# A change to a kernel

A Trainium2 kernel in raw Bass. Each change is traced through the code before it is run; then its result is given, and at the end why.

## The inputs

From the reference program:

~~~python
D_MODEL = 1024
BATCH = 1
SEQ = 256
DEPTH = 2
POOL_WINDOWS = (2, 4, 8, 16)
POOL_GROUPS = len(POOL_WINDOWS)
POOL_GROUP_DIM = D_MODEL // POOL_GROUPS
POOL_WIDTH = POOL_GROUPS * POOL_GROUP_DIM
ATTN_GROUPS = ((128, 1), (512, 4), (2048, 16))
HEADS_PER_GROUP = 4
N_HEADS = HEADS_PER_GROUP * len(ATTN_GROUPS)
HEAD_DIM = D_MODEL // 8
ATTN_WIDTH = N_HEADS * HEAD_DIM
ATTN_OUT = HEADS_PER_GROUP * HEAD_DIM
Q_BLOCK = 64
NEG_INF = -1e30
N_BUCKETS = 32
MAX_DISTANCE = 1024
D_FF = ((8 * D_MODEL // 3 + 255) // 256) * 256
CONV_WIDTH = 3
EPS = 1e-6
SPLITS = [int(s) for s in np.cumsum([POOL_WIDTH, ATTN_WIDTH, ATTN_WIDTH, ATTN_WIDTH, D_MODEL])]
IN_WIDTH = POOL_WIDTH + 3 * ATTN_WIDTH + 2 * D_MODEL
DEPTH_2 = 1
GRID_W = 64
CTX_LEN = 256
HEAD_DIM_2 = D_MODEL // 16
A_HEADS = 4
B_HEADS = 4
C_HEADS = 8
A_WIDTH = A_HEADS * HEAD_DIM_2
B_WIDTH = B_HEADS * HEAD_DIM_2
C_WIDTH = C_HEADS * HEAD_DIM_2
MIX_WIDTH = A_WIDTH + B_WIDTH + C_WIDTH
HGRN_CHUNK = 16
def setup_inputs(seed=0):
    out = dict(first_inputs(seed))
    for name, value in second_inputs(seed + 1).items():
        if name != "x":
            out[name + "_2"] = value
    return out
def setup_inputs(seed=0):
    import zlib
    import numpy as np
    out = dict(_drawn_inputs(seed))
    spreads = {}
    factors = {'pool_scale': 3.872,
     'norm1': 3.139,
     'conv_b': 17.528,
     'rel_bias': 2.947,
     'norm1_gain_2': 7.641,
     'norm2_gain_2': 36.6,
     'b_ada_2': 2.704,
     'hgrn_gn_gain_2': 64.0,
     'rwkv_w_up_2': 32.208,
     'rwkv_a0_2': 8.0,
     'rwkv_kk_scale_2': 64.0,
     'rwkv_k_a_2': 8.0,
     'rwkv_ln_gain_2': 64.0,
     'rwkv_ln_bias_2': 64.0,
     'na_q_gain_2': 64.0,
     'na_k_gain_2': 64.0,
     'na_rpb_2': 64.0,
     'b_router_group_2': 51.848,
     'b_router_expert_2': 64.0,
     'norm2': 5.626,
     'ctx_2': 3.043,
     'c_ctx_2': 4.304,
     'rwkv_w0_2': 8.0}
    for name, (base, spread) in spreads.items():
        noise = np.random.default_rng([zlib.crc32(name.encode()), seed]).standard_normal(out[name].shape)
        drawn = base * np.exp(spread * noise) if base else spread * noise
        out[name] = jnp.asarray(drawn.astype(out[name].dtype))
    for name, factor in factors.items():
        out[name] = (out[name] * factor).astype(out[name].dtype)
    return out
~~~

## The kernel

This version passes the check below. Parts that the changes do not touch are left out, as marked.

~~~python
from contextlib import ExitStack
import numpy as np
import concourse.bass as bass
from concourse import mybir
F32 = mybir.dt.float32
U32 = mybir.dt.uint32
ALU = mybir.AluOpType
ACT = mybir.ActivationFunctionType
AX_X = mybir.AxisListType.X
P = 128
D = 1024
KT = D // P
S = 256
ST = S // P
# ... lines 15 to 37 left out
    jobs = [("x1", j, "dve") for j in range(4)]
# ... lines 39 to 145 left out
N_EXP, PER_GROUP, MG, D_EXP = 32, 8, 4, 512
QUAD = 4
SLOTS_E = P // QUAD
TURNS = N_EXP // QUAD
TURN_BLOCKS = 3 * QUAD
# ... lines 151 to 232 left out
def second_plan():
    both = ("act", "dve")
    jobs = [("vec", 0, "dve")]
# ... lines 236 to 264 left out
            if 1 <= g < 17:
                jobs.append(("nt", g - 1, "act"))
            if g >= 2:
                jobs.append(("no", g - 2, "dve"))
        elif step == "group":
            jobs += group_jobs(*g)
    jobs += [("mt", j, "act") for j in range(3)]
    jobs += [("rc", 0, "dve")]
    jobs += [("st", i, "dve") for i in range(1, 7)]
    jobs += [("sa", j, "dve") for j in range(2)]
# ... lines 275 to 281 stand in the diff
assert len(JOB2) == len(JOBS2)
EMPTIED2 = {}
_count = {"act": 0, "dve": 0}
for _name, _j, _e in JOBS2:
    _count[_e] += 1
    EMPTIED2[(_name, _j)] = (_e, _count[_e])
def second_banks():
    order = [job[:2] for job in JOBS2 if job[0] != "wout"]
    for j, after in enumerate((("st", 3), ("st", 4), ("gg", 0), ("gg", 0))):
        order.insert(order.index(after) + 1 + (j == 3), ("wout", j))
# ... lines 292 to 304 left out
def second_constants():
# ... lines 306 to 326 left out
    pos = np.arange(S)
    inv = (np.float32(10000.0) ** (-np.arange(16, dtype=np.float32) / 16)).astype(np.float32)
    ang = np.concatenate([(pos // GRID_W).astype(np.float32)[:, None] * inv,
                          (pos % GRID_W).astype(np.float32)[:, None] * inv], axis=1)
# ... lines 331 to 344 left out
        pair = (s // (2 * b) == t // (2 * b)) & (s // b != t // b)
# ... lines 346 to 349 left out
    moe[:, P:2 * P] = 1.0
    moe[:, 2 * P:2 * P + S // SLOTS_E] = SLOTS_E * np.arange(S // SLOTS_E)
    moe[:, 2 * P + S // SLOTS_E:] = np.arange(SLOTS_E)
    return {"c2_base": base, "c2_attn": attn, "c2_levels": hg, "c2_moe": moe}
class Area:
    pass
class Chain:
    def __init__(self, eng, sem):
        self.eng, self.sem, self.base, self.n = eng, sem, 0, 0
    def __call__(self, ins):
# ... lines 360 to 366 stand in the diff
        def sb(name, shape, dt=F32):
            return ctx.enter_context(nc.sbuf_tensor(name, shape, dt))
        def sem(name):
            return ctx.enter_context(nc.semaphore(name))
        def rounded_views(*pieces):
            with ExitStack() as over:
                return [over.enter_context(nc.sbuf_tensor(name, shape, F32R if name[:3] != "gap" else F32))
                        for name, shape in pieces]
        F32R = mybir.dt.float32r
        [w_low] = rounded_views(("w_low", [P, SLOTS, BLOCK]))
# ... lines 377 to 380 left out
        ident = sb("ident", [P, P])
# ... lines 382 to 435 left out
        bank = [ctx.enter_context(nc.psum_tensor(f"bank{i}", [P, 512], F32)) for i in range(4)]
        ps_s = ctx.enter_context(nc.psum_tensor("ps_s", [P, 1024], F32))
        ps_t = ctx.enter_context(nc.psum_tensor("ps_t", [P, 1024], F32))
# ... lines 439 to 631 left out
        gsel, ge, gmx = part(ST, MG), part(ST, MG), part(ST)
        esel, eg, ee, emx = part(ST, MG, PER_GROUP), part(ST, PER_GROUP), part(ST, PER_GROUP), part(ST)
        sel1, sel2, m2, order = part(ST, PER_GROUP), part(ST, PER_GROUP), part(ST), part(PER_GROUP)
        sel = part(ST, N_EXP)
        over = part(S // SLOTS_E)
        most, sweeps_f = part(1), part(1)
        moe_c = part(2 * P + S // SLOTS_E)
        earlier, all_ones, sweep_from = moe_c[:, 0:P], moe_c[:, P:2 * P], moe_c[:, 2 * P:]
# ... lines 640 to 647 left out
        comb, posm = part(ST, N_EXP + QUAD), part(ST, N_EXP + QUAD)
        sweeps_i = part(1).bitcast(mybir.dt.int32)
        slot_no = part(SLOTS_E)
        pcol, ccol = part(ST, QUAD), part(ST, QUAD)
        pick, put = part(ST, P), part(ST, P)
# ... lines 653 to 657 left out
        banks8 = [b[:, :] for b in bank] + [ps_s[:, 0:512], ps_s[:, 512:1024], ps_t[:, 0:512], ps_t[:, 512:1024]]
        vec_in, early_in, base_in, late_in, mod_in = sem("vec_in"), sem("early_in"), sem("base_in"), sem("late_in"), sem("mod_in")
        rpb_in, rpb_out, nhank_in, moe_c_in, stored = sem("rpb_in"), sem("rpb_out"), sem("nhank_in"), sem("moe_c_in"), sem("stored")
        full2, moe_full, moe_used = sem("full2"), sem("moe_full"), sem("moe_used")
# ... lines 662 to 667 left out
        gexp_out, moe_sg, r3_ready = sem("gexp_out"), sem("moe_sg"), sem("r3_ready")
        xg_act, hidT_ready, rc_ready = sem("xg_act"), sem("hidT_ready"), sem("rc_ready")
        dve_emptied2 = sem("dve_emptied2")
        lb_ready, ms2, hn_ready = sem("lb_ready"), sem("ms2"), sem("hn_ready")
        ctx_ready, xs2_ready, mul_ready = sem("ctx_ready"), sem("xs2_ready"), sem("mul_ready")
        kc_ready, ksum_ready, xp_ready, lev_f = sem("kc_ready"), sem("ksum_ready"), sem("xp_ready"), sem("lev_f")
        hms_ready, mixa_ready = sem("hms_ready"), sem("mixa_ready")
        qk_turned, nneg_ready = sem("qk_turned"), sem("nneg_ready")
        reset_ready, kksq_ready, kn_ready, exp_in, group_ready = sem("reset_ready"), sem("kksq_ready"), sem("kn_ready"), sem("exp_in"), sem("group_ready")
        m0_done, mt_ready, state_ready = sem("m0_done"), sem("mt_ready"), sem("state_ready")
# ... lines 678 to 684 stand in the diff
        def wait_full2(eng, job):
            eng.wait_ge(full2, JOB2[job] + 1)
        def wait_emptied2(eng, job):
            who, n = EMPTIED2[job]
            eng.wait_ge(act_emptied2 if who == "act" else dve_emptied2, n)
        def wait_block2(eng, n):
            eng.wait_ge(loaded[SLOT2[n]], 16 * (NB1 // SLOTS + TURN2[n]))
        def expert_slot(m):
            return EXPERT_ORDER[m % SLOTS_X]
        def expert_block(m):
# ... lines 695 to 703 left out
        def turn(sw_, pair, odd, n, of):
            return sw_ * (TURNS * of) + pair * (2 * of) + (odd * of + n)
        def dispatched(sw_, pair, odd):
            return sw_ * TURNS + pair * 2 + (odd + 1)
# ... lines 708 to 718 left out
        def _(sp):
# ... lines 720 to 742 left out
            def flat(name, off, n, m):
                return bass.AP(tensor=d[name].tensor, offset=off, ap=[[m, n], [1, m]])
            def spread(name, off, n, parts=P):
                return bass.AP(tensor=d[name].tensor, offset=off, ap=[[0, parts], [1, n]])
            def mod_at(part_of, c, ap):
                at_ = (part_of // 2) * P * 512 + (part_of % 2) * 2 * SLOTS_E * 512 + c * 512
                return bass.AP(tensor=mod_dram.tensor, offset=at_, ap=ap)
            def bias_of_set(i):
                if i:
                    sp.wait_ge(mod_out, 16 * i)
                sp.dma_start(ada_sum, bass.AP(tensor=d["b_ada_2"].tensor, offset=ADA_COLS * i,
# ... lines 754 to 757 left out
            def early_load(j):
# ... lines 759 to 777 left out
                elif j == 4:
                    sp.dma_start(ctxb[:, :, :], d["ctx_2"][0].rearrange("(t p) n -> p t n", p=P)).then_inc(early_in, 16)
                    sp.dma_start(normf, spread("norm_f", 0, D)).then_inc(early_in, 16)
                    sp.dma_start(gain2, bass.AP(tensor=d["norm2_gain_2"].tensor, offset=0, ap=[[KT, P], [1, KT]]))\
# ... lines 782 to 789 left out
                elif j == 6:
                    sp.wait_ge(rpb_in, 16)
                    sp.dma_start(rpb_dram, rstage[:, :, :]).then_inc(rpb_out, 16)
                    for hd in range(2):
                        for dst, name in ((lng, "rwkv_ln_gain_2"), (lnb, "rwkv_ln_bias_2")):
                            sp.dma_start(dst[64 * hd:64 * hd + 64, :, :],
                                         bass.AP(tensor=d[name].tensor, offset=64 * hd, ap=[[0, 64], [P, 2], [1, 64]]))\
# ... lines 797 to 816 left out
            def gain_row(l, name):
                sp.dma_start(grow, bass.AP(tensor=d[name].tensor, offset=l * D, ap=[[0, P], [1, D]])).then_inc(gain_in, 16)
            for t in range(ST):
                sp.dma_start(h[:, t, :], d["x"][0, t * P:(t + 1) * P, :]).then_inc(h_in[t], 16)
            for n, (l, name, j) in enumerate(BLOCKS1):
# ... lines 822 to 837 left out
                if n == SLOTS - 1:
# ... lines 839 to 841 left out
                    sp.dma_start(inv[:, :, :], d["c_inv"].unsqueeze(0).broadcast_to([P, 4, S])).then_inc(inv_in, 16)
# ... lines 843 to 848 left out
                    for c, vec in enumerate(("c_2", "c_ctx_2")):
                        sp.dma_start(craw[:, c, :], bass.AP(tensor=d[vec].tensor, offset=0, ap=[[KT, P], [1, KT]]))\
# ... lines 851 to 854 left out
                if (l, name, j) == (0, "k", 1):
                    sp.wait_ge(tab_out, 16)
                    sp.dma_start(bias[:, :, :], bass.AP(tensor=tab_dram.tensor, offset=0,
# ... lines 858 to 874 left out
            for n in range(len(BLOCKS2)):
# ... lines 876 to 884 left out
                if n == 2:
                    sp.wait_ge(rpb_out, 16)
                    for q in range(2):
                        for r in range(6):
                            src = bass.AP(tensor=rpb_dram.tensor, offset=(1 - q + r) * P,
# ... lines 890 to 892 left out
            def load_pair(sw_, pair):
                for odd in range(2):
                    for b in range(TURN_BLOCKS):
                        m = odd * TURN_BLOCKS + b
                        which, c = b // QUAD, b % QUAD
                        s = expert_slot(m)
                        k = (2, 2, 1)[which]
                        src = gates_d[which][bass.ds(pair * (2 * QUAD) + odd * QUAD, QUAD)].rearrange("u (p k) n -> p u k n", p=P)
                        sp.wait_ge(moe_used, used_by(sw_, pair, m - SLOTS_X + 1))
                        sp.dma_start(expert_block(m).rearrange("p (u k n) -> p u k n", u=QUAD, k=k),
# ... lines 903 to 918 left out
        def _(pe):
# ... lines 920 to 922 left out
            def bias_table():
# ... lines 924 to 929 left out
                for l in range(DEPTH):
                    mm = pe.transpose(ps_s[:, 512 + l * VEC_ROWS:512 + (l + 1) * VEC_ROWS], rows[0:VEC_ROWS, l, :],
                                      ident[0:VEC_ROWS, 0:VEC_ROWS])
# ... lines 933 to 946 left out
            for l in range(DEPTH):
# ... lines 948 to 952 left out
                def x_job(name, j):
# ... lines 954 to 956 left out
                    for kk in range(4):
# ... lines 958 to 961 left out
                        else:
                            mm = pe.transpose(b[:, kk * P:(kk + 1) * P], xn[:, t, k * P:(k + 1) * P], ident[:, :])
                    mm.then_inc(bank_full, 1)
                def split_rows(name, j, xh, xl, tokens_out=False, low_ready=None, x_parts=None):
# ... lines 966 to 973 left out
                    for k in range(last + 1):
# ... lines 975 to 980 left out
                        for m, (ww, xx) in enumerate(((high, xh), (high, xl), (low, xh))):
                            for i in range(2):
                                part_of = slice(i * P, (i + 1) * P)
                                left, right = (xx[:, k, part_of], ww[:, k, :]) if tokens_out else \
                                    (ww[:, k, part_of], xx[:, k, :])
                                mm = pe.matmul(b[:, i * S:(i + 1) * S], left, right, start=k == 0 and m == 0 and i == 0,
                                               stop=k == last and m == 2, skip_group_check=True)
# ... lines 988 to 1007 left out
                def turn_probs(i):
# ... lines 1009 to 1011 left out
                    for k in range(NG * ST):
                        mm = pe.transpose(ps_t[:, k * P:(k + 1) * P], logit[:, i % 2, k * P:(k + 1) * P], ident[:, :])
# ... lines 1014 to 1081 left out
                for i in range(N_DOWN):
                    if l == DEPTH - 1 and i == 3:
                        wait_emptied(pe, l, ("up", FT - 1))
                        pe.wait_ge(vec_in, 16 * N_VEC2_DMA)
                        pe.transpose(bank2("vec", 0)[:, 0:N_VEC2], vrows[0:N_VEC2, :], ident[0:N_VEC2, 0:N_VEC2]).then_inc(full2, 1)
# ... lines 1087 to 1102 left out
            def fill(name, j):
                n = JOB2[(name, j)]
                assert n == done2[0], (name, j, JOBS2[done2[0]])
                done2[0] += 1
                return open_bank(name, j)
# ... lines 1108 to 1111 left out
            def mix_out(j, ks, last):
# ... lines 1113 to 1120 left out
                for k in ks:
                    mm = pe.matmul(b[:, :], mixT[:, k, t * P:(t + 1) * P], w2(B_WOUT + half)[:, k, :],
                                   start=not last and k == ks[0], stop=last and k == ks[-1], skip_group_check=True)
# ... lines 1124 to 1148 left out
            def turn4(name, j, src):
                b = fill(name, j)
                for kk_ in range(2):
                    for t in range(ST):
                        mm = pe.transpose(b[:, kk_ * S + t * P:kk_ * S + t * P + P], src(2 * j + kk_, t), ident[:, :])
                mm.then_inc(full2, 1)
            def heads64(b, chunks, lhs, rhs, start=True, stop=True, out=None, skip=False):
                for c in chunks:
                    for hd in range(2):
                        q = slice(64 * hd, 64 * hd + 64)
                        o = c if out is None else out(c)
                        mm = pe.matmul(b[q, 64 * o:64 * o + 64], lhs(q, c), rhs(q, c), start=start, stop=stop,
                                       skip_group_check=skip)
# ... lines 1162 to 1171 left out
            def level(name, j, par, parts):
                b = fill(name, j)
                q = slice(64 * par, 64 * par + 64)
# ... lines 1175 to 1178 left out
            idn = lambda q, c: ident[q, q]
# ... lines 1180 to 1182 left out
            def group_step(stage, g):
                dr, pr = g // 2, g % 2
                w = work[pr]
                if stage == "gates":
                    q = slice(64 * dr, 64 * dr + 64)
# ... lines 1188 to 1220 left out
                elif stage == "Psi":
                    wait_emptied2(pe, ("H", g))
                    b = fill("PS", g)
                    for c in every:
                        for hd in range(2):
                            q = slice(64 * hd, 64 * hd + 64)
# ... lines 1227 to 1244 left out
            def near(i):
                if i < 16:
                    hd, t = i // 2, i % 2
                    q = slice(64 * (hd % 2), 64 * (hd % 2) + 64)
# ... lines 1249 to 1251 left out
                if 1 <= i < 17:
                    b = fill("nt", i - 1)
                    pe.wait_ge(nprob_ready, i)
                    for k in range(4):
                        mm = pe.transpose(b[:, k * P:(k + 1) * P], nL[:, (i - 1) % 2, k * P:(k + 1) * P], ident[:, :])
# ... lines 1257 to 1265 left out
            for step, g in MIXER_STEPS:
                if step == "proj":
                    project(*g)
                elif step == "carry":
                    pe.wait_ge(kc_ready, 2)
                    for dr in range(2):
                        b = fill("kcT", dr)
                        for t in range(ST):
                            for pr in range(2):
                                mm = pe.transpose(b[:, t * A_W + pr * P:t * A_W + (pr + 1) * P],
                                                  Kd[:, dr, pr, t * P:(t + 1) * P], ident[:, :])
# ... lines 1277 to 1301 left out
                elif step == "hsum":
# ... lines 1303 to 1307 left out
                    for t in range(ST):
                        b = fill("ho", t)
                        for pr in range(2):
                            for dr in range(2):
                                pe.matmul(b[:, pr * P:(pr + 1) * P], Qd[:, dr, pr, t * P:(t + 1) * P], hst[:, dr, pr, :],
                                          start=dr == 0, stop=False, skip_group_check=True)
                            for hd in (2 * pr, 2 * pr + 1):
                                o = b[:, hd * 64:hd * 64 + 64]
                                pe.matmul(o, AT[:, hd % 2, t, pr, :], ai[:, t, hd * 64:hd * 64 + 64], start=False, stop=False,
                                          skip_group_check=True)
                                mm = pe.matmul(o, ATx[:, hd % 2, 1 - t, pr, :], ai[:, 1 - t, hd * 64:hd * 64 + 64],
                                               start=False, stop=True, skip_group_check=True)
# ... lines 1320 to 1380 left out
            for i in range(1, 7):
                b = fill("st", i)
                for g in range(4):
                    c = step_chunks(i)[g // 2]
                    for hd in range(2):
                        q = slice(64 * hd, 64 * hd + 64)
# ... lines 1387 to 1393 left out
            for dr in range(2):
                b = fill("sa", dr)
                for pr in range(2):
                    g = 2 * dr + pr
                    for c in lat:
                        i = 4 + (c if dr == 0 else 3 - c)
                        for hd in range(2):
                            q = slice(64 * hd, 64 * hd + 64)
# ... lines 1402 to 1406 left out
            for pr in range(2):
                for c in lat:
                    for hd in range(2):
                        q = slice(64 * hd, 64 * hd + 64)
# ... lines 1411 to 1420 left out
            for pr in range(2):
                for c in lat:
                    for hd in range(2):
                        q = slice(64 * hd, 64 * hd + 64)
# ... lines 1425 to 1429 left out
            for pr in range(2):
                for c in lat:
                    for hd in range(2):
                        q = slice(64 * hd, 64 * hd + 64)
# ... lines 1434 to 1443 left out
            def turn_h(j):
# ... lines 1445 to 1447 left out
                for kk in range(4):
                    k = 4 * half + kk
                    mm = pe.transpose(b[:, kk * P:(kk + 1) * P], h[:, t, k * P:(k + 1) * P], ident[:, :])
                mm.then_inc(full2, 1)
            def route(b, j):
                half, t = j // 2, j % 2
                wait_emptied2(pe, ("hx", j))
                for kk in range(4):
                    k = 4 * half + kk
                    mm = pe.matmul(b[:, t * 36:(t + 1) * 36], h2T[:, k, t * P:(t + 1) * P], wr[:, k, :],
                                   start=j == 0 and kk == 0, stop=half == 1 and kk == 3, skip_group_check=True)
                return mm
            mix_out(0, (2, 3), True)
            mix_out(1, (2, 3), True)
            turn_h(0)
            mix_out(2, (2, 3), True)
            turn_h(1)
            mix_out(3, (2, 3), True)
# ... lines 1466 to 1492 stand in the diff
                        for t in range(ST):
                            mm = pe.matmul(banks8[j][:, i * P:(i + 1) * P], xs[:, t, k * P:(k + 1) * P], pick[:, t, :],
# ... lines 1495 to 1507 stand in the diff
                        for u in range(QUAD):
                            q = slice(SLOTS_E * u, SLOTS_E * (u + 1))
                            mm = pe.matmul(banks8[2 + which][q, :], xg[:, k, q], ww[:, u, k % 2, :], start=k == 0,
                                           stop=k == KT - 1)
                    mm.then_inc(moe_used, 1)
                pe.wait_ge(moe_hid, turn(sw_, pair, odd, 1, 1))
                for k in range(D_EXP // P):
                    mm = pe.transpose(banks8[4][:, k * P:(k + 1) * P], hid[:, k::D_EXP // P], ident[:, :])
                mm.then_inc(moe_full, 1)
                pe.wait_ge(hidT_ready, turn(sw_, pair, odd, 1, 1))
                for k in range(D_EXP // P):
                    m = m0 + 2 * QUAD + k
                    pe.wait_ge(loaded[expert_slot(m)], expert_loads(sw_, pair, m))
                    ww = expert_block(m).rearrange("p (u n) -> p u n", u=QUAD)
                    for half in range(2):
                        for u in range(QUAD):
                            q = slice(SLOTS_E * u, SLOTS_E * (u + 1))
                            mm = pe.matmul(banks8[5 + half][q, :], hidT[:, k, q], ww[:, u, half * 512:(half + 1) * 512],
                                           start=k == 0, stop=k == D_EXP // P - 1)
                    mm.then_inc(moe_used, 1)
                for j in range(4):
                    half, t = j // 2, j % 2
                    if t == 0:
                        pe.wait_ge(yg_dve, turn(sw_, pair, odd, half + 1, 2))
                    pe.matmul(banks8[BACK[j]], putT[:, t, :], yg[:, half * 512:(half + 1) * 512], start=True, stop=True)\
                        .then_inc(moe_full, 1)
            pe.wait_ge(rt_done, 1)
            sweeps = pe.value_load(sweeps_i[0:1, 0:1], min_val=1, max_val=S // SLOTS_E)
            with pe.Fori(0, sweeps) as sw_:
                with pe.Fori(0, TURNS // 2) as pair:
                    for odd in range(2):
                        expert_turn(sw_, pair, odd)
        @block.scalar
        def _(act_eng):
            a = act_eng
            a.dma_start(grow[0:1, :], bass.AP(tensor=d["norm1"].tensor, offset=0, ap=[[0, 1], [1, D]])).then_inc(gain_in, 16)
            a.dma_start(ident[:, :], d["c_ident"]).then_inc(ident_in, 16)
# ... lines 1545 to 1555 left out
            def first_part(k):
                c = slice(4 * k, 4 * k + 4)
# ... lines 1558 to 1570 left out
            for l in range(DEPTH):
# ... lines 1572 to 1594 left out
                else:
                    for j in range(4):
                        t, half = j // 2, j % 2
                        c = slice(half * 512, (half + 1) * 512)
# ... lines 1599 to 1649 left out
                for j in range(4):
# ... lines 1651 to 1654 left out
                    for t in range(ST):
                        c = slice(j * HALF, (j + 1) * HALF)
# ... lines 1657 to 1698 left out
            for j in range(4):
                t, c = j // 2, slice((j % 2) * 512, (j % 2 + 1) * 512)
# ... lines 1701 to 1707 left out
            def full_bank(job):
                wait_full2(a, job)
                return bank2(*job)
            def x2_evac(name, dst, w, mul, add):
                for j in (0, 2):
                    b = full_bank((name, j))
# ... lines 1714 to 1718 left out
            def take(job, dst, func=ACT.Copy, scale=1.0, n=512, split=None):
                b = full_bank(job)[:, 0:n]
# ... lines 1721 to 1726 left out
            def project(name, j):
                if name == "aq":
                    take((name, j), aq[:, :, :], split=2)
                elif name in ("ff", "fb"):
                    f, kx = (fF, kF) if name == "ff" else (fB, kB)
                    b = full_bank((name, j))
# ... lines 1733 to 1740 left out
                elif name == "b":
                    b = full_bank((name, j))
# ... lines 1743 to 1757 left out
            def group_step(stage, g):
                dr, pr = g // 2, g % 2
                w = work[pr]
                if stage == "gates":
                    for name, dst, vec in (("wz", w.sw, "rwkv_w0_2"), ("az", w.aa, "rwkv_a0_2")):
                        c = VEC2[vec][0] + g
                        b = full_bank((name, g))
# ... lines 1765 to 1784 left out
                elif stage == "H":
                    b = full_bank(("H", g))
# ... lines 1787 to 1868 left out
            def expert_turn(sw_, pair, odd):
                m0 = odd * TURN_BLOCKS
                a.wait_ge(moe_full, turn(sw_, pair, odd, 1, 8))
# ... lines 1872 to 1875 left out
                a.wait_ge(moe_full, turn(sw_, pair, odd, 3, 8))
                a.activation(putT[:, :, :].rearrange("p t s -> p (t s)"), banks8[7][:, 0:ST * P], ACT.Copy)
                a.wait_ge(moe_used, used_by(sw_, pair, m0 + QUAD))
                a.activation(sg, banks8[2], ACT.Silu).then_inc(moe_sg, 1)
                a.wait_ge(moe_full, turn(sw_, pair, odd, 4, 8))
                a.activation(hidT[:, :, :].rearrange("p k s -> p (k s)"), banks8[4], ACT.Copy).then_inc(hidT_ready, 1)
# ... lines 1882 to 1888 left out
        def _(v):
# ... lines 1890 to 1905 left out
            def second_vectors():
                wait_full2(v, ("vec", 0))
                v.tensor_copy(cols2, bank2("vec", 0)[:, 0:N_VEC2]).then_inc(dve_emptied2, 1)
# ... lines 1909 to 2157 left out
            def full_bank(job):
                wait_full2(v, job)
                return bank2(*job)
            def x2_evac(name, dst, mul, add):
                for j in (1, 3):
# ... lines 2163 to 2166 left out
                    ins.then_inc(dve_emptied2, 1)
# ... lines 2168 to 2179 left out
            def shift(j):
                b = full_bank(("b", j))
# ... lines 2182 to 2193 left out
                ins.then_inc(dve_emptied2, 1)
            def level_f(n):
# ... lines 2196 to 2201 left out
                if n <= len(LEVELS):
# ... lines 2203 to 2205 left out
                    for r in range(2):
                        shape = [P, S // (2 * bw), bw]
                        chain(v.tensor_tensor(x[:, r, :, 0, :], x[:, r, :, 0, :],
                                              ip[:, r, :, 1, bw - 1:bw].broadcast_to(shape), ALU.mult))
                        chain(v.tensor_tensor(ip[:, r, :, 1, :], ip[:, r, :, 1, :],
                                              ip[:, r, :, 0, bw - 1:bw].broadcast_to(shape), ALU.mult))
            at3 = [AT[:, par, :, :, :].rearrange("p t r s -> p (t r) s") for par in range(2)]
            def near(i):
                if i < 16:
                    hd, t = i // 2, i % 2
                    o = 64 + 3 * (i % 4)
                    b = full_bank(("ns", i))
# ... lines 2218 to 2224 left out
                    v.tensor_scalar(L[:, S:T2], b[:, S:T2], H2 ** -0.5, None, ALU.mult).then_inc(dve_emptied2, 1)
                    wait_emptied2(v, ("ns", i))
                    chain(v.tensor_reduce(st[:, o + 2:o + 3], L, AX_X, ALU.max))
                    v.tensor_scalar(st[:, o:o + 1], st[:, o + 2:o + 3], -1.0, None, ALU.mult).then_inc(nneg_ready, 1)
                if i >= 2:
# ... lines 2230 to 2233 left out
                    b = full_bank(("no", i - 2))
                    v.tensor_scalar(mixtok[:, t, A_W + 64 * hd:A_W + 64 * hd + 64], b[:, 0:64], st[:, o + 2:o + 3], None,
                                    ALU.mult).then_inc(dve_emptied2, 1)
            def mask(m, dr, n=NCH):
                return rw_mask[:, 9 * dr + m:9 * dr + m + 1, :].broadcast_to([P, n, 64])
            def b3(job):
                return full_bank(job).rearrange("p (c t) -> p c t", t=64)
            idb = id64.unsqueeze(1).broadcast_to([P, NCH, 64])
            def group_step(stage, g):
                dr, pr = g // 2, g % 2
                w = work[pr]
                if stage == "gates":
# ... lines 2246 to 2255 left out
                    v.tensor_tensor(w.kapt[:, :, :], cc3, cc3[:, :, e:e + 1].broadcast_to([P, NCH, CH]), ALU.subtract)\
# ... lines 2257 to 2277 left out
                elif stage == "products":
                    v.tensor_tensor(w.LT[:, :, :], b3(("LT", g)), mask(0, dr), ALU.mult).then_inc(dve_emptied2, 1)
# ... lines 2280 to 2284 left out
                    v.tensor_tensor(w.X[:, :, :], idb, w.X[:, :, :], ALU.subtract).then_inc(dve_emptied2, 1)
                    wait_emptied2(v, ("L1", g))
                    v.tensor_tensor(w.MT[:, :, :], w.LT[:, :, :], mask(3, dr), ALU.mult).then_inc(mt_ready, 1)
                    v.tensor_tensor(w.M2T[:, :, :], b3(("M2T", g)), mask(0, dr), ALU.mult).then_inc(dve_emptied2, 1)
                    v.tensor_tensor(NN[:, g, :, :, :].rearrange("p a c t -> p (a c) t"), b3(("NN", g)), mask(1, dr), ALU.mult)\
                        .then_inc(dve_emptied2, 1)
                elif stage == "H":
                    chain(v.tensor_tensor(PhiT[:, g, :, :], idb, w.dend.unsqueeze(2).broadcast_to([P, NCH, 64]), ALU.mult))
                    v.tensor_tensor(PhiT[:, g, :, :], PhiT[:, g, :, :], b3(("PH", g)), ALU.subtract)\
                        .then_inc(dve_emptied2, 1)
# ... lines 2295 to 2299 left out
                elif stage[0] == "X":
                    n = int(stage[-1])
                    if n < 5:
                        v.tensor_tensor(w.X[:, :, :], w.X[:, :, :], b3(("XU", 8 * g + n)), ALU.subtract)\
                            .then_inc(dve_emptied2, 1)
                    v.tensor_tensor(w.XT[:, :, :], w.XT[:, :, :], b3(("XTU", 8 * g + n)), ALU.subtract)\
                        .then_inc(dve_emptied2, 1)
# ... lines 2307 to 2309 left out
            for step, g in MIXER_STEPS:
                if step == "proj" and g[0] == "b":
                    shift(g[1])
                elif step == "carry":
# ... lines 2314 to 2334 left out
                    for j in range(2):
                        b = full_bank(("hs", j))
                        v.tensor_tensor(hst[:, j, :, :], b[:, 0:A_W].rearrange("p (r m) -> p r m", r=2),
                                        ones_blk.unsqueeze(1).broadcast_to([P, 2, P]), ALU.mult).then_inc(dve_emptied2, 1)
                elif step == "diag":
                    for par in range(2):
                        b = full_bank(("diag", par))
                        v.tensor_copy(at3[par], b.rearrange("p (h s) -> p h s", h=4)).then_inc(dve_emptied2, 1)
                    wait_emptied2(v, ("diag", 1))
                elif step == "level":
                    level_f(g + 1)
                    for j in range(4):
# ... lines 2347 to 2349 left out
                        b = full_bank(("lev", 4 * g + j))
                        v.copy_predicated(at3[par], hg_mask[:, 2 * g + dr:2 * g + dr + 1, :].broadcast_to([P, 4, P]),
                                          b.rearrange("p (h s) -> p h s", h=4)).then_inc(dve_emptied2, 1)
                elif step == "cross":
                    level_f(len(LEVELS) + 1)
                elif step == "hout":
                    v.wait_ge(hsq_ready, 1)
                    chain(v.tensor_reduce(st[:, 32:40], hsq[:, :, :].rearrange("p t (h d) -> p (t h) d", d=64), AX_X, ALU.add))
# ... lines 2358 to 2361 left out
                    chain(v.tensor_tensor(hv, hv, st[:, 32:40].unsqueeze(2).broadcast_to([P, 8, 64]), ALU.mult))
                    chain(v.tensor_tensor(ho[:, :, :], ho[:, :, :], hgain.unsqueeze(1).broadcast_to([P, ST, A_W]), ALU.mult))
                    v.tensor_tensor(mixtok[:, :, 0:A_W], ho[:, :, :], ag[:, :, :], ALU.mult).then_inc(mixa_ready, 1)
                    v.wait_ge(mixa_ready, 1)
                elif step == "window":
                    b = full_bank(("nb", g))
                    v.tensor_tensor(nbias[:, g, :, :], b[:, 0:384].rearrange("p (r c) -> p r c", r=6),
                                    win.unsqueeze(1).broadcast_to([P, 6, 64]), ALU.add).then_inc(dve_emptied2, 1)
                elif step == "qsum":
                    for j, dst in enumerate((nst[0:8, 0, :], nst[0:8, 1:3, :].rearrange("p a s -> p (a s)"))):
                        b = full_bank(("qs", j))
                        v.tensor_scalar(dst, b[0:8, 0:S * (j + 1)], 1.0 / 64, EPS, ALU.mult, ALU.add).then_inc(dve_emptied2, 1)
# ... lines 2374 to 2380 left out
                elif step == "qnorm":
                    v.wait_ge(nroot_ready, 1)
                    v.reciprocal(nst[0:8, :, :], nst[0:8, :, :]).then_inc(nrec_ready, 1)
                    for j in range(6):
                        x = cq[:, 2 * j:2 * j + 2, :].rearrange("p a s -> p (a s)") if j < 2 else ck[:, j - 2, :]
                        v.scalar_tensor_tensor(x, x, col("na_q_gain_2" if j < 2 else "na_k_gain_2", 0), full_bank(("qn", j)),
                                               ALU.mult, ALU.mult).then_inc(dve_emptied2, 1)
                    wait_emptied2(v, ("qn", 5))
                elif step == "rope":
                    x = (cq, cq, ck, ck)[g][:, 2 * (g % 2):2 * (g % 2) + 2, 0:S]
                    tr = nrot[:, 0:2, :]
                    b = full_bank(("rope", g)).rearrange("p (i s) -> p i s", i=2)
                    chain(v.tensor_tensor(tr, b, sin.unsqueeze(1).broadcast_to([P, 2, S]), ALU.mult))
                    chain(v.tensor_tensor(x, x, cos.unsqueeze(1).broadcast_to([P, 2, S]), ALU.mult))
                    v.tensor_tensor(x, x, tr, ALU.add).then_inc(dve_emptied2, 1)
# ... lines 2396 to 2398 left out
                elif step == "knorm":
                    for pr in range(2):
                        v.tensor_scalar(kk_sq[pr], full_bank(("kn", pr)), 1e-24, None, ALU.max).then_inc(dve_emptied2, 1)
# ... lines 2402 to 2409 left out
                elif step == "bstart":
                    v.memset(ones, 1.0)
                    wrs = work[0].tmp2[:, 0:KT * 36].rearrange("p (k n) -> p k n", k=KT)
                    chain(v.tensor_tensor(wrs, wr[:, :, :], col("mod_moe", 0, 8).unsqueeze(2).broadcast_to([P, KT, 36]), ALU.mult))
                    chain(v.tensor_reduce(wr_sum, wrs.rearrange("p k n -> p n k"), AX_X, ALU.add))
                    v.tensor_tensor(wr[:, :, :], wr[:, :, :], mul_rt.unsqueeze(2).broadcast_to([P, KT, 36]), ALU.mult)\
# ... lines 2416 to 2428 left out
            v.tensor_tensor(rbias[:, 0:36], full_bank(("rc", 0))[:, 0:36], rbias[:, 0:36], ALU.add).then_inc(dve_emptied2, 1)
# ... lines 2430 to 2437 left out
            for i in range(1, 7):
                b = full_bank(("st", i))[:, 0:256].rearrange("p (g t) -> p g t", g=4)
# ... lines 2440 to 2445 left out
                ins.then_inc(dve_emptied2, 1)
            for dr in range(2):
                v.tensor_tensor(nSA[:, 2 * dr:2 * dr + 2, :, :], Hn[:, 2 * dr:2 * dr + 2, :, :],
                                full_bank(("sa", dr)).rearrange("p (g c t) -> p g c t", g=2, c=LCH), ALU.subtract)\
                    .then_inc(dve_emptied2, 1)
# ... lines 2451 to 2457 left out
            s8 = lambda x: x.unsqueeze(2).broadcast_to([P, 8, 64])
            g4 = lambda x: x.unsqueeze(2).broadcast_to([P, 2, LCH, 64])
# ... lines 2460 to 2462 left out
            chain(v.tensor_reduce(st[:, 48:56], yv, AX_X, ALU.add))
# ... lines 2464 to 2466 left out
            chain(v.tensor_reduce(st[:, 32:40], ysq[:, :, :], AX_X, ALU.add))
# ... lines 2468 to 2471 left out
            for r in range(2):
                chain(v.tensor_tensor(y4[:, r, :, :], y4[:, r, :, :], lng[:, r:r + 1, :].broadcast_to([P, LCH, 64]), ALU.mult))
                chain(v.tensor_tensor(y4[:, r, :, :], y4[:, r, :, :], lnb[:, r:r + 1, :].broadcast_to([P, LCH, 64]), ALU.add))
                chain(v.tensor_tensor(ysq[:, 4 * r:4 * r + 4, :], vtk[:, r, 0:LCH, :],
                                      bo[:, 4 * r:4 * r + 4].unsqueeze(2).broadcast_to([P, LCH, 64]), ALU.mult))
# ... lines 2477 to 2480 left out
            for j in range(4):
                half, t = j // 2, j % 2
                tm = mixtok[:, :, :].rearrange("p t n -> p (t n)")[:, 0:512]
                c = slice(half * 512, half * 512 + 512)
                chain(v.tensor_tensor(tm, full_bank(("wout", j)), gmix[:, c], ALU.mult))
                v.tensor_tensor(h[:, t, c], h[:, t, c], tm, ALU.add).then_inc(dve_emptied2, 1)
# ... lines 2487 to 2492 left out
            chain(v.tensor_reduce(st[:, 12:14], st[:, 40:44].rearrange("p (t c) -> p t c", t=ST), AX_X, ALU.add))
# ... lines 2494 to 2497 left out
            b = full_bank(("rt", 0))
# ... lines 2499 to 2501 left out
            ins.then_inc(dve_emptied2, 1)
            wait_emptied2(v, ("rt", 0))
            v.memset(st[:, 61:62], 0.0).then_inc(moe_used, 1)
            gl, el = rl[:, :, 0:MG], rl[:, :, MG:36].rearrange("p t (g e) -> p t g e", g=MG)
            def b2(x, n):
                return x.unsqueeze(2).broadcast_to([P, ST, n])
            def first_max(dst, src, mx, n):
                chain(v.tensor_reduce(mx, src, AX_X, ALU.max))
                chain(v.tensor_tensor(dst, src, b2(mx, n), ALU.is_equal))
                chain(v.tensor_tensor(dst, dst, order[:, 8 - n:8].unsqueeze(1).broadcast_to([P, ST, n]), ALU.mult))
                chain(v.tensor_reduce(m2, dst, AX_X, ALU.max))
                chain(v.tensor_tensor(dst, dst, b2(m2, n), ALU.is_equal))
            first_max(gsel, gl, gmx, MG)
            chain(v.tensor_tensor(ge, gl, b2(gmx, MG), ALU.subtract))
            for t in range(ST):
                chain(v.tensor_tensor(esel[:, t, :, :], el[:, t, :, :],
                                      gsel[:, t, :].unsqueeze(2).broadcast_to([P, MG, PER_GROUP]), ALU.mult))
            chain(v.tensor_reduce(eg, esel[:, :, :, :].rearrange("p t g e -> p t e g"), AX_X, ALU.add))
            first_max(sel1, eg, emx, PER_GROUP)
            chain(v.tensor_tensor(ee, eg, b2(emx, PER_GROUP), ALU.subtract))
            v.scalar_tensor_tensor(eg, sel1, NEG, eg, ALU.mult, ALU.add).then_inc(gexp_in, 1)
# ... lines 2523 to 2528 stand in the diff
            chain(v.tensor_tensor(ee, ee, sel1, ALU.mult))
            chain(v.tensor_reduce(emx, ee, AX_X, ALU.add))
            chain(v.reciprocal(emx, emx))
            chain(v.tensor_tensor(emx, emx, gmx, ALU.mult))
            chain(v.tensor_tensor(ee, ee, b2(emx, PER_GROUP), ALU.mult))
            for t in range(ST):
# ... lines 2535 to 2563 stand in the diff
                                          of_quad(ccol[:, t, :]), ALU.mult)
# ... lines 2565 to 2571 stand in the diff
            def expert_turn(sw_, pair, odd):
                m0 = odd * TURN_BLOCKS
                v.wait_ge(moe_full, turn(sw_, pair, odd, 2, 8))
                for i in range(4):
                    ins = v.tensor_scalar(xg[:, 4 + i, :], banks8[1][:, i * P:(i + 1) * P], mulT[:, 2, 4 + i:5 + i],
                                          mod2[:, 0, 4 + i:5 + i], ALU.mult, ALU.add)
                ins.then_inc(xg_dve, 1)
                v.wait_ge(moe_used, used_by(sw_, pair, m0 + 2 * QUAD))
                v.wait_ge(moe_sg, turn(sw_, pair, odd, 1, 1))
# ... lines 2581 to 2587 stand in the diff
                    c = slice(half * 512, (half + 1) * 512)
                    v.tensor_tensor(yg[:, c], banks8[5 + half], gmoe[:, c], ALU.mult).then_inc(yg_dve, 1)
                for j in range(4):
                    half, t = j // 2, j % 2
                    hv = h[:, t, half * 512:half * 512 + 512]
                    v.wait_ge(moe_full, turn(sw_, pair, odd, 5 + j, 8))
                    v.tensor_tensor(hv, hv, banks8[BACK[j]], ALU.add).then_inc(y_done, 1)
                v.wait_ge(y_done, turn(sw_, pair, odd, 8, 4))
            v.wait_ge(rt_done, 1)
            sweeps = v.value_load(sweeps_i[0:1, 0:1], min_val=1, max_val=S // SLOTS_E)
            per_sweep = 1 + TURNS * DISPATCH_CHAIN
            with v.Fori(0, sweeps) as sw_:
                with v.Fori(0, TURNS // 2) as pair:
                    for odd in range(2):
                        expert_turn(sw_, pair, odd)
                chain.base, chain.n = sw_ * per_sweep + (second + TURNS * DISPATCH_CHAIN), 0
                chain(v.tensor_scalar(posm[:, :, :], posm[:, :, :], -float(SLOTS_E), None, ALU.add))
        @block.gpsimd
        def _(g_eng):
# ... lines 2607 to 2609 left out
            for l in range(DEPTH):
                wait_emptied(g_eng, l, ("u", 3))
                for g, window in enumerate(POOL_WINDOWS):
# ... lines 2613 to 2621 left out
                    chain(g_eng.tensor_tensor(dst[:, :, 0:S], src[:, :, o:o + S],
                                              inv[:, g:g + 1, :].broadcast_to([P, 2, S]), ALU.mult))
# ... lines 2624 to 2644 left out
            for n in range(len(LEVELS) + 2):
# ... lines 2646 to 2651 left out
                if n <= len(LEVELS):
# ... lines 2653 to 2655 left out
                    for r in range(2):
                        shape = [P, S // (2 * bw), bw]
                        chain(g_eng.tensor_tensor(x[:, r, :, 1, :], x[:, r, :, 1, :],
                                                  ip[:, r, :, 0, 0:1].broadcast_to(shape), ALU.mult))
                        chain(g_eng.tensor_tensor(ip[:, r, :, 0, :], ip[:, r, :, 0, :],
                                                  ip[:, r, :, 1, 0:1].broadcast_to(shape), ALU.mult))
# ... lines 2662 to 2680 left out
~~~

## The check

Each version is built for the chip and then run in the instruction-level simulator with its race detector on. The run must end, and the outputs must be finite and agree with the reference within bounds. A version can fail by a data race, a semaphore race, a deadlock, NaN or inf, wrong values, a read of memory that it has not written, or a refusal by the build. The simulator fills memory that was never written with NaN and refuses most reads of bytes that still belong to an earlier tile.

## Change 1, to the kernel above

~~~diff
--- before.py
+++ after.py
@@ -275,7 +275,7 @@
     jobs += [("y", 0, "act"), ("bon", 0, "act"), ("gg", 0, "act"), ("bT", 0, "act")]
     jobs += [("wout", 0, "dve"), ("wout", 1, "dve"), ("hx", 0, "act"), ("wout", 2, "dve"), ("hx", 1, "act"), ("wout", 3, "dve"),
              ("hx", 2, "act"), ("hx", 3, "act")]
-    jobs += [("rt", 0, "dve"), ("pos", 0, "dve")]
+    jobs += [("rt", 0, "dve"), ("tot", 0, "dve"), ("pos", 0, "dve")]
     return jobs
 JOBS2 = second_plan()
 JOB2 = {(name, j): n for n, (name, j, _) in enumerate(JOBS2)}
@@ -360,7 +360,7 @@
         self.n += 1
         ins.then_inc(self.sem, 1)
         self.eng.wait_ge(self.sem, self.base + self.n)
-DISPATCH_CHAIN = 3
+DISPATCH_CHAIN = 2
 def build(nc, d, out):
     ctx = ExitStack()
     with ctx:
@@ -678,7 +678,7 @@
         bonus_in, ycent_ready, yms_ready, yb_ready = sem("bonus_in"), sem("ycent_ready"), sem("yms_ready"), sem("yb_ready")
         xs3_ready, gexp_in, rt_done = sem("xs3_ready"), sem("gexp_in"), sem("rt_done")
         moe_hid, y_done, sel_ready = sem("moe_hid"), sem("y_done"), sem("sel_ready")
-        disp_ready, xg_dve, yg_dve = sem("disp_ready"), sem("xg_dve"), sem("yg_dve")
+        disp_ready, pick_ready, xg_dve, yg_dve = sem("disp_ready"), sem("pick_ready"), sem("xg_dve"), sem("yg_dve")
         rstage_zero, fk_ready, lev_b, mask_ready = sem("rstage_zero"), sem("fk_ready"), sem("lev_b"), sem("mask_ready")
         def bank2(name, j):
             return banks8[BANK2[(name, j)]]
@@ -1466,27 +1466,29 @@
             turn_h(2)
             rt = open_bank("rt", 0)
             route(rt, 0)
+            route(rt, 1)
             turn_h(3)
-            for j in range(1, 4):
+            for j in range(2, 4):
                 mm = route(rt, j)
             assert done2[0] == JOB2[("rt", 0)]
             done2[0] += 1
             mm.then_inc(full2, 1)
             pe.wait_ge(moe_c_in, 32)
             pe.wait_ge(sel_ready, 1)
+            b = fill("tot", 0)
+            pe.matmul(b[:, 0:N_EXP], all_ones, sel[:, 0, :], start=True, stop=False)
+            pe.matmul(b[:, 0:N_EXP], all_ones, sel[:, 1, :], start=False, stop=True).then_inc(full2, 1)
             b = fill("pos", 0)
             both_t = sel[:, :, :].rearrange("p t e -> p (t e)")
             pe.matmul(b[:, 0:2 * N_EXP], earlier, both_t, start=True, stop=False, skip_group_check=True)
-            pe.matmul(b[:, N_EXP:2 * N_EXP], all_ones, sel[:, 0, :], start=False, stop=True, skip_group_check=True)
-            pe.matmul(b[:, 2 * N_EXP:3 * N_EXP], all_ones, sel[:, 0, :], start=False, stop=False, skip_group_check=True)
-            pe.matmul(b[:, 2 * N_EXP:3 * N_EXP], all_ones, sel[:, 1, :], start=False, stop=True, skip_group_check=True)\
+            pe.matmul(b[:, N_EXP:2 * N_EXP], all_ones, sel[:, 0, :], start=False, stop=True, skip_group_check=True)\
                 .then_inc(full2, 1)
             assert done2[0] == len(JOBS2)
             def expert_turn(sw_, pair, odd):
                 m0 = odd * TURN_BLOCKS
                 if odd == 0:
                     pe.wait_ge(xs3_ready, 2)
-                pe.wait_ge(disp_ready, dispatched(sw_, pair, odd))
+                pe.wait_ge(pick_ready, dispatched(sw_, pair, odd))
                 for j in range(2):
                     for i in range(4):
                         k = 4 * j + i
@@ -1495,13 +1497,15 @@
                                            start=t == 0, stop=t == ST - 1)
                     mm.then_inc(moe_full, 1)
                 pe.wait_ge(y_done, turn(sw_, pair, odd, 4, 4))
-                for t in range(ST):
-                    mm = pe.transpose(banks8[7][:, t * P:(t + 1) * P], put[:, t, :], ident[:, :])
-                mm.then_inc(moe_full, 1)
                 pe.wait_ge(xg_act, turn(sw_, pair, odd, 1, 1))
-                pe.wait_ge(xg_dve, turn(sw_, pair, odd, 1, 1))
                 for m in range(2 * QUAD):
                     which, c = m // QUAD, m % QUAD
+                    if m == 2:
+                        pe.wait_ge(disp_ready, dispatched(sw_, pair, odd))
+                        for t in range(ST):
+                            mm = pe.transpose(banks8[7][:, t * P:(t + 1) * P], put[:, t, :], ident[:, :])
+                        mm.then_inc(moe_full, 1)
+                        pe.wait_ge(xg_dve, turn(sw_, pair, odd, 1, 1))
                     pe.wait_ge(loaded[expert_slot(m0 + m)], expert_loads(sw_, pair, m0 + m))
                     ww = expert_block(m0 + m).rearrange("p (u k n) -> p u k n", u=QUAD, k=2)
                     for k in (2 * c, 2 * c + 1):
@@ -2523,6 +2527,11 @@
             v.wait_ge(gexp_in, 1)
             first_max(sel2, eg, emx, PER_GROUP)
             chain(v.tensor_tensor(sel1, sel1, sel2, ALU.add))
+            for t in range(ST):
+                ins = v.tensor_tensor(sel[:, t, :].rearrange("p (g e) -> p g e", g=MG),
+                                      gsel[:, t, :].unsqueeze(2).broadcast_to([P, MG, PER_GROUP]),
+                                      sel1[:, t, :].unsqueeze(1).broadcast_to([P, MG, PER_GROUP]), ALU.mult)
+            ins.then_inc(sel_ready, 1)
             v.wait_ge(gexp_out, 1)
             chain(v.tensor_reduce(gmx, ge, AX_X, ALU.add))
             chain(v.reciprocal(gmx, gmx))
@@ -2535,29 +2544,29 @@
                 chain(v.tensor_tensor(comb[:, t, 0:N_EXP].rearrange("p (g e) -> p g e", g=MG),
                                       gsel[:, t, :].unsqueeze(2).broadcast_to([P, MG, PER_GROUP]),
                                       ee[:, t, :].unsqueeze(1).broadcast_to([P, MG, PER_GROUP]), ALU.mult))
-            v.tensor_scalar(sel[:, :, :], comb[:, :, 0:N_EXP], 0.0, None, ALU.is_gt).then_inc(sel_ready, 1)
-            v.wait_ge(sel_ready, 1)
-            b = full_bank(("pos", 0))
-            chain(v.tensor_reduce(most, b[:, 2 * N_EXP:3 * N_EXP], AX_X, ALU.max))
-            chain(v.tensor_scalar(over, sweep_from, most, None, ALU.is_lt))
+            chain(v.tensor_copy(comb[:, :, N_EXP:], comb[:, :, 0:QUAD]))
+            chain(v.tensor_reduce(most, full_bank(("tot", 0))[:, 0:N_EXP], AX_X, ALU.max))
+            v.tensor_scalar(over, sweep_from, most, None, ALU.is_lt).then_inc(dve_emptied2, 1)
+            wait_emptied2(v, ("tot", 0))
             chain(v.tensor_reduce(sweeps_f, over, AX_X, ALU.add))
             v.tensor_copy(sweeps_i, sweeps_f).then_inc(rt_done, 1)
+            b = full_bank(("pos", 0))
             chain(v.scalar_tensor_tensor(posm[:, :, 0:N_EXP], b[:, 0:2 * N_EXP].rearrange("p (t e) -> p t e", t=ST), 1.0,
                                          sel[:, :, :], ALU.add, ALU.mult))
             v.tensor_scalar(posm[:, :, 0:N_EXP], posm[:, :, 0:N_EXP], -1.0, None, ALU.add).then_inc(dve_emptied2, 1)
             wait_emptied2(v, ("pos", 0))
-            chain(v.tensor_copy(comb[:, :, N_EXP:], comb[:, :, 0:QUAD]))
             chain(v.tensor_scalar(posm[:, :, N_EXP:], posm[:, :, 0:QUAD], -float(SLOTS_E), None, ALU.add))
             def of_quad(x):
                 return x.unsqueeze(2).broadcast_to([P, QUAD, SLOTS_E])
             slots = slot_no.unsqueeze(1).broadcast_to([P, QUAD, SLOTS_E])
-            def dispatch(first):
-                chain(v.tensor_copy(ccol[:, :, :], comb[:, :, first]))
+            def dispatch(first, n):
                 chain(v.tensor_copy(pcol[:, :, :], posm[:, :, first]))
                 for t in range(ST):
                     ins = v.tensor_tensor(pick[:, t, :].rearrange("p (u s) -> p u s", u=QUAD), slots,
                                           of_quad(pcol[:, t, :]), ALU.is_equal)
-                chain(ins)
+                ins.then_inc(pick_ready, 1)
+                chain(v.tensor_copy(ccol[:, :, :], comb[:, :, first]))
+                v.wait_ge(pick_ready, n)
                 for t in range(ST):
                     ins = v.tensor_tensor(put[:, t, :].rearrange("p (u s) -> p u s", u=QUAD),
                                           pick[:, t, :].rearrange("p (u s) -> p u s", u=QUAD),
@@ -2565,7 +2574,7 @@
                 ins.then_inc(disp_ready, 1)
             v.memset(pick[:, 0, 0:1], 0.0).then_inc(y_done, 4)
             v.wait_ge(y_done, 4)
-            dispatch(slice(0, QUAD))
+            dispatch(slice(0, QUAD), 1)
             v.wait_ge(xs3_ready, 2)
             v.memset(order[:, 0:1], 0.0).then_inc(moe_used, 1)
             second = chain.base + chain.n
@@ -2581,7 +2590,7 @@
                 v.tensor_tensor(hid, banks8[3], sg, ALU.mult).then_inc(moe_hid, 1)
                 chain.base = sw_ * per_sweep + pair * (2 * DISPATCH_CHAIN) + (second + odd * DISPATCH_CHAIN)
                 chain.n = 0
-                dispatch(bass.ds(pair * (2 * QUAD) + (odd + 1) * QUAD, QUAD))
+                dispatch(bass.ds(pair * (2 * QUAD) + (odd + 1) * QUAD, QUAD), dispatched(sw_, pair, odd + 1))
                 assert chain.n == DISPATCH_CHAIN
                 v.wait_ge(moe_used, used_by(sw_, pair, m0 + TURN_BLOCKS))
                 for half in range(2):
~~~

### Trace

1. Hunks in order.
   - Plan: ("tot", 0, "dve") is inserted between rt and pos, and DISPATCH_CHAIN goes from 3 to 2.
   - Semaphores: pick_ready is new.
   - PE routing: route(rt, 1) moves ahead of turn_h(3). Totals go to their own bank "tot", and pos keeps columns 0:64.
   - PE turn: the gather waits on pick_ready. The put transposes, the disp_ready wait and the xg_dve wait move to m == 2.
   - DVE routing: sel is built from gsel and sel1 before gexp_out. The comb tail copy moves up. most/over read tot.
   - DVE dispatch: pick signals pick_ready, ccol is copied after pick, and put waits for n.

2. Do the job counts agree? PE order is rt (full2 inc), `fill("tot", 0)` with one inc on its second matmul, then `fill("pos", 0)` with one inc. done2 therefore reaches len(JOBS2). On DVE, the rt increment comes first, then `over` increments dve_emptied2 for tot, then posm increments it for pos. EMPTIED2 counts in that same order. The waits for tot and pos name the right values.

3. Is the routing reorder safe for accumulation? Route 0 has start only at kk 0, on columns 0:36. That clears the whole bank's bits, as the Trainium skill's PSUM page describes. Route 1 writes columns 36:72 with bits clear, so its first product overwrites and the rest add. Routes 2 and 3 then add to both halves. Moving route 1 changes neither sum. Its operand needs `wait_emptied2(pe, ("hx", 1))`. ACT takes hx jobs in plan order, and hx 1 precedes hx 3, which PE has not yet produced. The printed lines show nothing that makes ACT's take of hx 1 need turn_h(3). hx 3 and rt are distinct banks if the allotment held before, since rt was already open across turn_h(3). The allotment lines themselves are left out.

4. tot values: start=True clears the bank and writes all_ones times sel[:, 0], then adds sel[:, 1]. Columns 0:32 hold per-expert totals on every partition, as columns 64:96 of pos did. pos writes 0:64 with start, then adds to 32:64, whose bits are set. Both are correct. If tot and pos shared a bank, open_bank's wait for the former occupant could be met, because DVE empties tot without needing pos.

5. Is new sel equal to the old? gsel is one-hot. sel1 is the sum of two masks, and `eg = sel1*NEG + eg` pushes the first winner away, so sel1 is 0 or 1. The product is one on exactly the two experts. comb is gsel times ee, where ee is an exponential masked by sel1. Old and new agree unless a weight underflows, and then its contribution is zero anyway. The operand shapes are those of the comb product further down: [P, 4, 8] views in SBUF.

6. The removed `v.wait_ge(sel_ready, 1)`: does DVE read sel without a wait? A same-engine read after write needs a semaphore (the Trainium skill's VectorE page). The only DVE reader is posm. Before it, DVE waits full2 for tot. PE gives that increment after its own sel_ready wait, and sel_ready is attached to the t = 1 product. The t = 0 product precedes it on a strict FIFO engine. The order holds through PE.

7. The early writes: sel comes after `chain(...sel1, sel1, sel2)`, so sel1 is complete. gsel was chained long before. Later changes to emx, gmx and ee do not touch sel, gsel or sel1. The comb tail copy follows chained comb writes and is itself chained. Whether sel's bytes lie over older live data depends on omitted area lines. It is allotted beside esel, sel1 and sel2, which DVE already writes at that point.

8. sweep_from: who waits for the moe_c load on DVE's behalf? PE waits `moe_c_in, 32` before tot, and DVE waits full2 of tot before `over`. `most` is chained before use as scalar. `over` is waited through wait_emptied2. sweeps_i follows chained sweeps_f and raises rt_done. PE may now reach rt_done before posm is done, but then it stops at pick_ready, which comes after the pos bank is emptied. So the gather into banks8[0] and [1] cannot meet a DVE read of tot or pos.

9. pick_ready values:
   - First dispatch: pick_ready = 1, wait 1. PE turn 0 needs 0 + 0 + 1 = 1.
   - Turn 0 dispatches with n = dispatched(0, 0, 1) = 2, the second increment.
   - Turn 1 gives n = 3; pair 1, odd 0 needs 2 + 1 = 3.
   - Turn 7 gives n = 6 + 3 = 9; sweep 1 turn 0 needs 8 + 1 = 9.
   disp_ready keeps the same numbering. Only DVE increments either, once per dispatch.

10. Chain: dispatch makes two chain calls (pcol, ccol), which matches the assert and 2. Turn 0 base is second, turn 1 is second + 2, pair 3 odd 1 is second + 14. The sweep end has base second + 16, n = 1, and per_sweep = 17. The next sweep starts at second + 17. Correct.

11. Does put read pick and ccol safely? ccol is chained, and pick has `v.wait_ge(pick_ready, n)` before put. On the next dispatch, pick, pcol, ccol and put are rewritten. The previous put's reads ended before disp_ready, which PE waits on at m == 2. DVE then waits moe_used for the eighth block before hid, ahead of dispatch. PE's put transposes sit before block 2, hence before that eighth increment. pick's gather reads come earlier still. All rewrites are ordered, provided used_by counts blocks as its calls suggest.

12. Do blocks 0 and 1 read xg too soon? m = 0 gives c = 0, k 0 and 1; m = 1 gives k 2 and 3. DVE writes `xg[:, 4 + i, :]`, so k 4..7 are its part, and ACT's is 0..3, covered by the xg_act wait. m = 2 needs k 4 and 5 and waits xg_dve first. m = 4..7 come after. In the odd turn the test still uses m, not m0 + m, so it fires once per turn.

13. Could the delayed transposes collide or deadlock?
    - They write banks8[7], after the y_done wait that frees the prior turn's outputs. The open gate group is in banks8[2], so its bits survive.
    - moe_full still runs 1, 2, 3 (put), 4 (hid), 5..8.
    - ACT waits 1, then 3, then moe_used for sg. PE reaches 3 after blocks 0 and 1, needing xg_act (ACT gave it already), disp_ready (previous DVE turn) and loads. DVE gives xg_dve after moe_full 2. No cycle appears.
    - putT is written by ACT before hidT_ready, which PE awaits before the output matmuls. putT's former readers precede the transposes on PE.

14. Gather against the previous turn: banks8[0] was released by xg_act and banks8[1] by xg_dve at m == 2, both awaited in that turn. pick_ready arrives somewhat sooner than disp_ready, but PE has already run its whole previous turn, so nothing else rested on disp_ready there.

15. Weighing: no fault follows from the printed lines. Residual doubt lies in the bank allotment and area overlaps that are omitted. The riskiest new access is the gather's read of pick before put is finished. It is closed by `ins.then_inc(pick_ready, 1)` with PE's `pe.wait_ge(pick_ready, dispatched(sw_, pair, odd))`, while put keeps its own disp_ready wait. A pass is forecast.

Verdict before the run: it passes the check (chance of passing: 90 in 100).

### Result

The version failed with a semaphore race.

~~~text
SemaphoreRace: PE (I-11309) increments semaphore 187:moe_used from 12 to 13 and is not ordered after SP (I-427)'s wait for it >= 12, which can be met by DVE (I-15314) (incremented it to 12) and also by this update: on hardware the wait may pass after either.
~~~

## Trying a fix

SP's wait for `moe_used` >= 12 can pass on DVE's increment to 12, while PE's increment from 12 to 13 has no order against it. The likely setting is that 12 signals precede the experts, DVE's last being `v.memset(order[:, 0:1], 0.0).then_inc(moe_used, 1)`, after the first dispatch. Before the change PE waited for `xg_dve` ahead of block 0, and DVE raises that after the memset. The change moved that wait to m == 2, and `pick_ready` and `xg_act` do not cover the memset. Block 0's increment may therefore arrive first and stand in for DVE's. PE must take its first block increment after every earlier signal. A PE wait on `used_by(sw_, pair, m0)` supplies this without delaying DVE's dispatch for `xs3_ready`; blocks 2 onward retain `xg_dve`.

~~~diff
--- before.py
+++ after.py
@@ -1499,4 +1499,5 @@
                 pe.wait_ge(y_done, turn(sw_, pair, odd, 4, 4))
                 pe.wait_ge(xg_act, turn(sw_, pair, odd, 1, 1))
+                pe.wait_ge(moe_used, used_by(sw_, pair, m0))
                 for m in range(2 * QUAD):
                     which, c = m // QUAD, m % QUAD
~~~

ACT waits with m0 + QUAD after four blocks and DVE with m0 + 2 * QUAD after eight, so m0 should name the count before block 0. In the first turn PE then follows DVE's memset; later the count is its own finished blocks. DVE needs nothing from PE's expert blocks to reach the memset, so no cycle appears. The left-out body of `used_by` and a fault hidden behind this one are the remaining risks, both modest. Chance of passing: 87 in 100.

The patched version passed the check.

The pass confirms that PE's new wait closes the reported race and that no further fault hid behind it; no chip ran the patched version. For the check it cures the fault and keeps the change: only PE's blocks 0 and 1 and the put transposes of the first turn gain an order, after DVE's memset, while the gather still starts on `pick_ready`. That the memset is DVE's increment to 12, and the meaning of `used_by`, are inferred, since they rest on left-out lines, and the cause and forecast say as much with "likely" and "should". No other printed place needs the same wait.

## Why change 1 failed

The rule that decides is the one for a wait for at least a count: an increment that the wait did not count is safe when it is ordered after the wait, or after the increments that the wait counted. PE's increment was ordered after neither.

Before the change `pe.wait_ge(xg_dve, turn(sw_, pair, odd, 1, 1))` stood ahead of block 0, and DVE reaches its first `xg_dve` only after the memset, so that wait ordered the two increments as well as guarding `xg`.

A chip could pass SP's wait after either increment; the memset stands behind DVE's wait for `xs3_ready` at 2, and PE has made the same wait before its gather. The signals that DVE gave earlier precede `pick_ready`, which PE has also awaited.

On a chip. Likely no harm to the result on a chip follows (not run), but if SP's wait passes on PE's increment, nothing orders the memset's own write to `order` before the load that SP then starts.

The trace in hindsight. Step 12 moved with the `xg_dve` wait to `m == 2` and asked only whether `xg` is read too early. It did not ask what else stood behind that wait in the first turn: `mm.then_inc(moe_used, 1)` of blocks 0 and 1. Step 9 listed who increments `pick_ready` and `disp_ready`, but no step did so for `moe_used`. Step 11 used it only as a PE block count, "provided used_by counts blocks", although `v.memset(order[:, 0:1], 0.0).then_inc(moe_used, 1)` stands in the diff's context just below the changed `dispatch` call.

Step 13 counted `moe_full` and followed the waits for a cycle, but did not ask what orders the increments of `moe_used`. Step 14's claim about `disp_ready` holds for the data, and in the first dispatch `disp_ready` too is raised before the memset; the same question was never put to the moved `xg_dve` wait. Placing `pick_ready`, the memset and `xg_dve` in DVE order beside PE's first two blocks would have shown the two unordered increments. Step 15 then named the gather's read of `pick` as the riskiest access, which was ordered, and missed the semaphore.

To carry over. When a wait is moved later past an instruction that increments a semaphore, list every engine that increments that semaphore and every wait on it. Check, in the first trip too, that each increment which a wait does not count is still ordered after that wait or after the increments it counts.
